# A change to a kernel

A Trainium2 kernel in raw Bass. Each change is traced through the code before it is run; then its result is given, and at the end why.

## The inputs

From the reference program:

~~~python
D_MODEL = 1024
BATCH = 1
SEQ = 256
DEPTH = 2
HEAD_DIM = 64
RWKV_DIM = 3 * D_MODEL // 8
CONV_DIM = D_MODEL // 4
ATTN_DIM = D_MODEL - RWKV_DIM - CONV_DIM
RWKV_HEADS = RWKV_DIM // HEAD_DIM
CONV_GROUPS = CONV_DIM // HEAD_DIM
ATTN_HEADS = ATTN_DIM // HEAD_DIM
DECAY_LORA = 32
ICLR_LORA = 32
VRES_LORA = 16
GATE_LORA = 64
RWKV_IN = 3 * RWKV_DIM + DECAY_LORA + ICLR_LORA + GATE_LORA
CONV_IN = 3 * CONV_DIM
ATTN_IN = 3 * ATTN_DIM
N_IN = RWKV_IN + CONV_IN + ATTN_IN
CONV_WIDTH = 3
DILATED_PATTERNS = ((128, 1), (512, 4), (2048, 16))
ATTN_BLOCK = 128
DIL_SPAN = ATTN_BLOCK * 16
ROPE_THETA = 10000.0
D_FF = 3584
N_EXPERTS = 8
TOP_K = 2
MOE_BLOCK = 128
N_DENSE = (DEPTH + 1) // 2
N_MOE = DEPTH // 2
NORM_EPS = 1e-6
GN_EPS = 64e-5
kernel_name = 'hybrid_rwkv7_shortconv_dilatedattn_moe'
~~~

The reference program's inputs, by name, type and shape:

~~~text
x: float32 [1, 256, 1024]
mix_norm: float32 [2, 1024]
w_in: float32 [2, 1024, 3200]
tshift_mu: float32 [2, 1280]
vres_w_in: float32 [1, 1024, 16]
vres_mu: float32 [1, 16]
vres_v0: float32 [1, 384]
vres_v2: float32 [1, 16, 384]
decay_w0: float32 [2, 384]
decay_w2: float32 [2, 32, 384]
iclr_a0: float32 [2, 384]
iclr_a2: float32 [2, 32, 384]
gate_g2: float32 [2, 64, 384]
k_k: float32 [2, 384]
k_a: float32 [2, 384]
r_k: float32 [2, 6, 64]
ln_x_w: float32 [2, 384]
ln_x_b: float32 [2, 384]
conv_w: float32 [2, 3, 256]
conv_out_norm: float32 [2, 4, 64]
q_norm: float32 [2, 64]
k_norm: float32 [2, 64]
attn_out_norm: float32 [2, 6, 64]
w_o: float32 [2, 1024, 1024]
ffn_norm: float32 [2, 1024]
dense_wg: float32 [1, 1024, 3584]
dense_wu: float32 [1, 1024, 3584]
dense_wd: float32 [1, 3584, 1024]
router: float32 [1, 1024, 8]
moe_wg: float32 [1, 8, 1024, 3584]
moe_wu: float32 [1, 8, 1024, 3584]
moe_wd: float32 [1, 8, 3584, 1024]
~~~

## The kernel

This version passes the check below. Parts that the changes do not touch are left out, as marked.

~~~python
from collections import namedtuple
from contextlib import ExitStack
import numpy as np
import concourse.bass as bass
from concourse import mybir
F32 = mybir.dt.float32
F32R = mybir.dt.float32r
I32 = mybir.dt.int32
U32 = mybir.dt.uint32
U8 = mybir.dt.uint8
ALU = mybir.AluOpType
ACT = mybir.ActivationFunctionType
AX = mybir.AxisListType
P = 128
D = 1024
T = 256
L = 2
KT = D // P
# ... lines 19 to 25 left out
NE = 8
C = 64
NC = T // C
CW = 512
NJ = F // CW
# ... lines 31 to 41 left out
SEL_ROWS = 12
SEL_STEP = 32
SEL_GROUPS = (3, 2)
# ... lines 45 to 52 left out
PARAM_COLS = {}
# ... lines 54 to 57 left out
    PARAM_COLS[_name] = (_at, _n)
    _at += _n
N_PARAM = _at
# ... lines 61 to 95 left out
    put("iota", np.tile(i, (P, 1)))
# ... lines 97 to 120 left out
def decoder_trunk(nc, x, consts, masks, params, lora, vres_v2, w_in, w_tail, w_o, dense_wg, dense_wu, dense_wd,
                  router, gains, moe_wg, moe_wu, moe_wd, out):
    with ExitStack() as ctx:
        def sem(name):
            return ctx.enter_context(nc.semaphore(name))
# ... lines 126 to 130 left out
        spare = ctx.enter_context(nc.sbuf_tensor("spare", [P, EXTRA], F32))
# ... lines 132 to 134 left out
        w_hi = ctx.enter_context(nc.sbuf_tensor("w_hi", [P, PIECES, PIECE], F32R))
        w_lo = ctx.enter_context(nc.sbuf_tensor("w_lo", [P, PIECES, PIECE], F32R))
# ... lines 137 to 141 left out
        psum = ctx.enter_context(nc.psum_tensor("bank", [P, 8, 512], F32))
        bank = [psum[:, b, :] for b in range(8)]
# ... lines 144 to 156 left out
        prm = keep.take(L * N_PARAM)
        lora_w = keep.take(L * RW).rearrange("p (l n) -> p l n", l=L)
        v2w = keep.take(RW)
        router_w = keep.take(KT * NE).rearrange("p (k n) -> p k n", k=KT)
        xT = keep.take(KT * T).rearrange("p (k t) -> p k t", k=KT)
        hT = keep.take(KT * T).rearrange("p (k t) -> p k t", k=KT)
        small = keep.take(320)
# ... lines 164 to 169 stand in the diff
        v_att = keep.take(2 * RW).rearrange("p (b n) -> p b n", b=2)
        v_first = keep.take(NRT * T).rearrange("p (i t) -> p i t", i=NRT)
        w65 = keep.take(NRT * NC * (C + 1)).rearrange("p (i c t) -> p i c t", i=NRT, c=NC)
        QUAD = 2 * NRT * C
# ... lines 174 to 212 left out
        xb = moe.take(KT * C).rearrange("p (k t) -> p k t", k=KT)
# ... lines 214 to 216 left out
        x_tok = moe.take(2 * D).rearrange("p (b d) -> p b d", b=2)
# ... lines 218 to 229 left out
        slot_gates = moe.take(2)
        rank_sums = moe.take(3 * NE)
        act_b = [xT.rearrange("p k t -> p (k t)")[:, n * CW:(n + 1) * CW] for n in range(2)]
        sil_b = [xT.rearrange("p k t -> p (k t)")[:, n * CW:(n + 1) * CW] for n in range(2, 4)]
# ... lines 234 to 239 stand in the diff
        picked = moe.take(2 * NE * NE).rearrange("p (b q e) -> p b q e", b=2, q=NE)
        rank_of = moe.take(2 * NE)
        gain_rows = spare[:, 0:D]
        row_sums = small[:, 166:170]
        pv_tok = small[:, 208:208 + 2 * VRES].rearrange("p (b n) -> p b n", b=2)
# ... lines 245 to 253 left out
        def const(name, rows=P):
            at, n = CONST_COLS[name]
            return cst[0:rows, at:at + n]
        def param(l, name, i=0):
            at = l * N_PARAM + PARAM_COLS[name][0] + i
            return prm[:, at:at + 1]
        def spread(ap, n):
            return ap.rearrange("p (a m) -> p a m", a=1).to_broadcast([ap.shape[0], n, ap.shape[1]])
        def stretch(ap, n):
            return ap.rearrange("p (m a) -> p m a", a=1).to_broadcast([ap.shape[0], ap.shape[1], n])
# ... lines 264 to 289 left out
        ident = const("ident")
        ones = const("ones")
# ... lines 292 to 310 left out
        ss_ready = sem("ss_ready")
        ms_ready = sem("ms_ready")
        rt_ready = sem("rt_ready")
# ... lines 314 to 402 left out
        da_high = sem("da_high")
        da_low = sem("da_low")
        x_ffn = sem("x_ffn")
        logit_done = sem("logit_done")
        pe_turned = sem("pe_turned")
# ... lines 408 to 413 stand in the diff
        rows_out = sem("rows_out")
        gain_in = sem("gain_in")
        router_set = sem("router_set")
        ht_ready = sem("ht_ready")
        hot_ready = sem("hot_ready")
        row_squared = sem("row_squared")
# ... lines 420 to 425 left out
        ga_done = sem("ga_done")
        ga_kept = sem("ga_kept")
        ga_low = sem("ga_low")
        raw_read = sem("raw_read")
        raw_kept = sem("raw_kept")
# ... lines 431 to 501 left out
        slot_of, count_of, before = [], [], []
# ... lines 503 to 558 left out
        def _(sp):
            sp.dma_start(cst[:, 0:2 * P], consts[:, 0:2 * P]).then_inc(ident_in, 16)
            sp.dma_start(x_tok, x.rearrange("(b p) d -> p b d", p=P)).then_inc(x_in, 16)
            sp.dma_start(prm, params).then_inc(params_in, 16)
# ... lines 563 to 640 left out
            def then(ins):
                pool_steps[0] += 1
                ins.then_inc(pool_step, 1)
                pool.wait_ge(pool_step, pool_steps[0])
# ... lines 645 to 707 left out
        def _(pe):
            def mm(out_, lhsT, rhs, start=True, stop=True):
                return pe.matmul(out_, lhsT, rhs, start=start, stop=stop)
# ... lines 711 to 734 left out
            def keep_awake(b, products):
                for _ in range(products):
                    mm(bank[b][:, 0:T], ident, cst[:, 0:T])
# ... lines 738 to 758 left out
            def head_sum(n, tiles, b):
                for t in by_group(n, len(tiles)):
                    r0 = SEL_STEP * group_of(n, t)
                    first = t == min(v for v in range(len(tiles)) if group_of(n, v) == group_of(n, t))
# ... lines 763 to 808 left out
            def project_together(l, ch, mine, us0, hooks):
                for q in range(PIECES):
# ... lines 811 to 815 left out
                    for i in range(2):
# ... lines 817 to 830 left out
                        for m, (kind, n) in enumerate(mine):
                            b, at, _ = bank_place(l, us0 + m)
                            o = bank[b][:, at:at + T]
                            first, final = k == 0 and m % 2 == 0, k == KT - 1
                            if kind == "cm":
                                ws = slice(i * CW + n % 4 * P, i * CW + (n % 4 + 1) * P)
                                last = three(o, w_hi[:, q, ws], w_lo[:, q, ws], h_hi[:, k, :], h_lo[:, k, :],
                                             first, final, skip_group_check=True)
                            else:
                                ws, hs = slice(i * CW + 2 * P, i * CW + 4 * P), slice(n * P, (n + 1) * P)
                                last = three(o, h_hi[:, k, hs], h_lo[:, k, hs], w_hi[:, q, ws], w_lo[:, q, ws],
                                             first, final, skip_group_check=True)
# ... lines 843 to 857 left out
            def out_tile(l, i, ms, final=False):
# ... lines 859 to 861 left out
                for m in ms:
                    ws = slice(m * P, (m + 1) * P)
                    last = three(bank[WO_BANKS[m // 2]][:, m % 2 * T:(m % 2 + 1) * T], w_hi[:, i % 4, ws],
                                 w_lo[:, i % 4, ws], h_hi[:, k, :], h_lo[:, k, :], i == 0 and m % 2 == 0, final,
                                 skip_group_check=True)
# ... lines 867 to 871 left out
            def recurrence(l):
# ... lines 873 to 997 left out
                def state_terms(c, lhs, rhs, start, stop):
                    for h in range(HEADS):
                        e = h % 2 * HD
                        last = pe.matmul(bank[4][e:e + HD, h // 2 * HD:(h // 2 + 1) * HD], token_block(lhs, h, c),
                                         token_block(rhs, h, c), start=start and h < 2, stop=stop,
                                         skip_group_check=True)
                    return last
                def outputs(chunks, lhs, rhs, first):
                    for h in range(HEADS):
                        for c in chunks:
                            q = c % 2 * C
                            last = pe.matmul(bank[(5, 2)[c // 2]][q:q + C, h * HD:(h + 1) * HD], block_of(lhs, h, c),
                                             token_block(rhs, h, c), start=first and h == 0, stop=not first,
                                             skip_group_check=True)
# ... lines 1012 to 1099 left out
            def times_v(l, h):
# ... lines 1101 to 1105 left out
                mm(bank[3][:, 448:512], probs_t[:, 2 * P:3 * P], v_att[:, 1, cols], False, True).then_inc(pv_done, 1)
            def turn_rows(i):
                pe.wait_ge(wo_added, 4 * (L - 1) + i + 1)
# ... lines 1109 to 1130 left out
            for l in range(L):
# ... lines 1132 to 1149 left out
                for u, unit in enumerate(us):
# ... lines 1151 to 1167 left out
                    if at == ("cm", 14):
                        pe.wait_ge(bonus_in, l + 1)
                        for i in range(NRT):
                            last = mm(bank[(4, 7)[i // 2]][:, i % 2 * T:i % 2 * T + T], const("pair"), tmp2[:, i, :])
# ... lines 1172 to 1176 left out
                for j in range(4):
# ... lines 1178 to 1183 left out
                        last.then_inc(pc_free, 2)
                    if j and l:
                        turn_rows(j - 1)
                    elif j:
                        sum_squares(1, 2 * j - 2)
# ... lines 1189 to 1195 stand in the diff
                    keep_awake(2, 1)
                    spread_rms(1)
                    keep_awake(2, 3)
                    def columns(kind, j):
                        if j:
                            pe.wait_ge(ds_done if kind == "g" else da_ready, j)
                        for q in range(4):
                            pe.wait_ge(lo_ready, DENSE0 + 4 * place_of[(kind, j)] + q + 1)
                            for i in range(2):
# ... lines 1205 to 1217 left out
                                for t in range(4):
                                    ws = slice(i * CW + t * P, i * CW + (t + 1) * P)
                                    last_ = three_w(bank[(0 if kind == "g" else 2) + t // 2][:, t % 2 * T:t % 2 * T + T],
                                                    w_hi[:, q, ws], w_lo[:, q, ws], h_hi[:, k, :], h_lo[:, k, :],
                                                    k == 0 and t % 2 == 0, k == KT - 1)
                            last_.then_inc(pc_free, 1)
                    def down_piece(j, q, dts):
                        for dt in dts:
                            ws = slice(dt * P, (dt + 1) * P)
                            last_ = three_w(bank[4 + dt // 2][:, dt % 2 * T:dt % 2 * T + T],
# ... lines 1228 to 1231 left out
                        return last_
# ... lines 1233 to 1237 left out
                    def last_down():
                        down(NJ - 1, range(0, 2))
                        pe.wait_ge(lo_ready, DENSE0 + PIECES_E)
                        for r in range(4):
                            for q in range(2, 4):
                                last_ = down_piece(NJ - 1, q, (2 * r, 2 * r + 1))
                            last_.then_inc(dn_done, 1)
# ... lines 1245 to 1251 left out
                        keep_awake(1, 1)
                        spread_rms(2)
                        keep_awake(1, 2)
                    def three_w(*a):
                        return three(*a, skip_group_check=True)
                    for kind, j in ORDER:
                        if kind == "d" and j == NJ - 1:
                            last_down()
                        elif kind == "d":
# ... lines 1261 to 1276 stand in the diff
                        for b in range(2):
# ... lines 1278 to 1288 stand in the diff
                last_.then_inc(ga_done, 1)
            def slot_pairs(e, rows, at):
                for b in range(2):
                    last_ = mm(bank[7][:, at:at + 2], rows[:, b, :], token_gate[:, b, e, :], b == 0, b == 1)
                last_.then_inc(pairs_done, 1)
            def column_chunk(kind, j, seen):
# ... lines 1295 to 1297 left out
                for q in range(4):
# ... lines 1299 to 1301 left out
                    for i in range(2):
                        k = 2 * q + i
                        ks, cs = slice(k * P, (k + 1) * P), slice(i * CW, (i + 1) * CW)
                        last_ = three(b[:, :], xg_hi[:, ks], xg_lo[:, ks], w_hi[:, q, cs], w_lo[:, q, cs],
                                      k == 0, k == KT - 1)
                    last_.then_inc(pc_free, 1)
            def turn(j, seen):
# ... lines 1309 to 1311 left out
                for i in range(4):
                    last_ = pe.transpose(bank[6][:, i * P:(i + 1) * P], act_b[j % 2][:, i * P:(i + 1) * P], ident)
                last_.then_inc(at_done, 1)
            def down_half(j, q, hf):
                ks, cs = slice(q * P, (q + 1) * P), slice(hf * CW, (hf + 1) * CW)
                return three(bank[4 + hf][:, :], at_hi[:, j % 2, ks], at_lo[:, j % 2, ks],
                             w_hi[:, q, cs], w_lo[:, q, cs], j == 0 and q == 0, j == NJ - 1 and q == 3)
            def down(j, seen):
                pe.wait_ge(at_low, seen.turned_kept + (j + 1))
                for q in range(4):
                    pe.wait_ge(lo_ready, seen.pieces + (MOE0 + 4 * place_of[("d", j)] + q + 1))
                    for hf in range(2):
                        last_ = down_half(j, q, hf)
                    last_.then_inc(pc_free, 1)
# ... lines 1326 to 1335 left out
            def half_columns(j, hf, seen):
# ... lines 1337 to 1341 left out
                for k in range(4 * hf, 4 * hf + 4):
                    for g, w in enumerate(slots):
                        last_ = pe.matmul(bank[j % 2][g * C:(g + 1) * C, :], xb[:, k, :], w[:, k % 4, :],
                                          start=k == 0, stop=k == KT - 1, skip_group_check=True)
                last_.then_inc(raw_read, 2)
            def turn_half(j, seen):
                pe.wait_ge(raw_kept, seen.raws + (j + 1))
                for i in range(4):
                    last_ = pe.transpose(bank[6][:, i * P:(i + 1) * P], raw_b[j % 2][:, i * P:(i + 1) * P], ident)
                last_.then_inc(at_done, 1)
            def down_rows(j, hf, seen):
                i = place_b[("d", j, hf)]
                pe.wait_ge(ring_in[seen.slots[i]], seen.fills + seen.counts[i])
                for q in (2 * hf, 2 * hf + 1):
                    w = half_rows(seen.slots[i])[:, q % 2, :]
                    for g in range(2):
                        last_ = pe.matmul(bank[4][g * C:(g + 1) * C, :], act_t[j % 2][:, q, :],
                                          w[:, g * CW:(g + 1) * CW], start=j == q == 0, stop=j == NJ - 1 and q == 3,
                                          skip_group_check=True)
                last_.then_inc(raw_read, 1)
            def add_up(q, b):
# ... lines 1363 to 1366 left out
                for n, p in enumerate(pending(q)):
                    for hf in range(2):
                        cs = slice(hf * C, (hf + 1) * C)
                        if SEATS[p] == P:
                            last_ = pe.matmul(bank[2 + hf][:, :], to_token[n][:, b, :],
                                              rows_of(p)[:, hf * CW:(hf + 1) * CW], start=False, stop=p == q - 1,
                                              skip_group_check=True)
                        else:
                            last_ = pe.matmul(bank[2 + hf][:, :], to_token[n][cs, b, :], yb[cs, :], start=True,
                                              stop=p == q - 1, skip_group_check=True)
                last_.then_inc(sums_done, 1)
# ... lines 1378 to 1389 left out
            def expert(q):
                seen, after = seen_before(q), seen_before(q + 1)
                if behind_full(q):
# ... lines 1393 to 1395 left out
                    begin(q + 1)
# ... lines 1397 to 1405 left out
                if q + 1 < NE:
                    (gather if SEATS[q + 1] == P else gather_half)(q + 3, hot[(q + 1) % 2])
                if q >= 2:
                    pe.wait_ge(gate_ready, q - 1)
                slot_pairs(q, hot[q % 2], q % 2 * 2)
# ... lines 1411 to 1416 left out
                if q + 1 < NE:
                    begin(q + 1)
                    pe.wait_ge(yg_kept, after.outs)
            def begin(q):
                seen = seen_before(q)
                if SEATS[q] == P:
                    column_chunk("g", 0, seen)
                    column_chunk("u", 0, seen)
                else:
# ... lines 1426 to 1431 stand in the diff
                slot_pairs(e, hot[0], 0)
            def over_pass():
                hots = NE + 2
                over_start(0, hots)
                column_chunk("g", 0, over_seen(0))
                column_chunk("u", 0, over_seen(0))
                with pe.Fori(0, NE - 1) as e:
                    full_chunks(over_seen(e))
                    over_start(e + 1, e + (hots + 1))
                    down(NJ - 1, over_seen(e))
                    column_chunk("g", 0, over_seen(e + 1))
                    column_chunk("u", 0, over_seen(e + 1))
# ... lines 1444 to 1450 stand in the diff
            pe.wait_ge(flag_ready, 1)
            over_full = pe.value_load(flag[0:1, 0:1])
            with pe.If(over_full > 0):
                over_pass()
        @block.scalar
        def _(act):
            steps = [0]
            def then(ins):
                steps[0] += 1
                ins.then_inc(act_step, 1)
                act.wait_ge(act_step, steps[0])
# ... lines 1462 to 1480 left out
            def keep_rows(hf):
                act.wait_ge(pe_turned, hf + 1)
                for b in range(2):
                    act.activation(hT[:, 4 * hf + 2 * b:4 * hf + 2 * b + 2, :].rearrange("p k t -> p (k t)"), bank[ROWS_BANKS[hf][b]][:, :], ACT.Square,
# ... lines 1485 to 1490 stand in the diff
                    between(range(0, 2))
                if n == 1:
                    between(range(0, 1))
                for i in range(KT // tiles):
# ... lines 1495 to 1499 left out
                act.wait_ge(ss_ready, n + 1)
                act.activation(rms, bank[SUM_BANKS[n]][:, 0:2], ACT.Sqrt, bias=eps, scale=1.0 / D).then_inc(rt_ready, 1)
                between(range(2, 3))
            def first_norm():
# ... lines 1504 to 1507 left out
                for b in range(2):
                    last = act.activation(scratch[:, b, :], x_tok[:, b, :], ACT.Square, accum_out=x_sums[:, b:b + 1])
                last.then_inc(ss_ready, 1)
                act.wait_ge(ss_ready, 1)
                act.activation(rms, x_sums, ACT.Sqrt, bias=eps, scale=1.0 / D).then_inc(rt_ready, 1)
# ... lines 1513 to 1523 left out
            def root(n):
                act.wait_ge(hs_rec, n + 1)
                rows = slice(0, SEL_STEP * SEL_GROUPS[n % 2])
                act.activation(head_rn[rows, :], head_rn[rows, :], ACT.Sqrt).then_inc(hs_root, 1)
# ... lines 1528 to 1554 left out
            def recurrence(l):
# ... lines 1556 to 1623 left out
                act.activation(small[:, 96:108], small[:, 96:108], ACT.Sqrt, bias=eps, scale=1.0 / HD).then_inc(on_root, 1)
# ... lines 1625 to 1629 left out
                for i in range(NRT):
                    act.activation(h_hi[:, 5 + i, :], bank[(4, 3)[i // 2]][:, i % 2 * T:i % 2 * T + T], ACT.Identity,
                                   scale=param(l, "out_g", i)).then_inc(att_out, 1)
                act.wait_ge(gn_var, l + 1)
                act.activation(small[:, 64:76], small[:, 64:76], ACT.Sqrt, bias=gn_eps, scale=1.0 / HD).then_inc(gn_root, 1)
# ... lines 1635 to 1646 left out
            def exponentials(l, h):
                a = HEADS * l + h
                act.wait_ge(mx_ready, a + 1)
                for b, cols in enumerate((slice(0, P), slice(P, 3 * P))):
                    pr = probs[a % 2][:, cols]
                    at_ = 2 * (a % 2) + b
# ... lines 1653 to 1675 left out
            for l in range(L):
# ... lines 1677 to 1717 left out
                for kind, n in [("cm", n) for n in (4, 5, 6, 7, 12, 13, 14, 15)]:
                    keep_unit(l, kind, n)
                    if (kind, n) == ("cm", 5):
# ... lines 1721 to 1723 left out
                        act.activation(w65, w65, ACT.Exp, scale=-DECAY).then_inc(w_ready, 1)
# ... lines 1725 to 1730 left out
                if l:
# ... lines 1732 to 1734 left out
                    act.wait_ge(ss_ready, 4)
                    act.activation(rms, rms, ACT.Sqrt, bias=eps, scale=1.0 / D).then_inc(rt_ready, 1)
# ... lines 1737 to 1742 left out
                if l == 0:
# ... lines 1744 to 1758 left out
                    for j in range(1, NJ):
                        dense_split("g", j)
                        dense_high(j - 1)
                        dense_split("u", j)
                        dense_silu(j)
# ... lines 1764 to 1769 stand in the diff
            def write_rows():
                act.wait_ge(sums_added, 2 * combined(NE))
                act.dma_start(out.rearrange("(b p) d -> p b d", p=P), x_tok).then_inc(out_set, 16)
            def gathered(seen):
                for f in range(2):
                    act.wait_ge(ga_done, seen.turned_x + (f + 1))
                    copy(xg_hi[:, f * CW:(f + 1) * CW], bank[1 + 2 * f][:, :]).then_inc(ga_kept, 1)
# ... lines 1777 to 1796 left out
            def keep_out(q, seen, into):
                act.wait_ge(pc_free, seen.pieces + (MOE0 + PIECES_E + PIECES))
                act.wait_ge(gate_ready, seen.pairs + 1)
                for hf in range(2):
                    act.activation(into[:, hf * 512:(hf + 1) * 512], bank[4 + hf][:, :], ACT.Identity,
                                   scale=slot_gates[:, q:q + 1]).then_inc(yg_kept, 1)
            def half_x(seen):
                act.wait_ge(ga_done, seen.turned_x + 1)
                copy(xb.rearrange("p k t -> p (k t)"), bank[1][:, :]).then_inc(ga_kept, 1)
# ... lines 1806 to 1814 left out
            def keep_half_out(q, seen):
                act.wait_ge(raw_read, seen.halves + PER_E)
                act.wait_ge(gate_ready, seen.pairs + 1)
                act.activation(yb, bank[4][:, :], ACT.Identity, scale=slot_gates[:, q:q + 1]).then_inc(yg_kept, 1)
# ... lines 1819 to 1842 left out
            def begin(q):
                if SEATS[q] == P:
                    gathered(seen_before(q))
                    split("g", 0, seen_before(q))
                else:
                    half_x(seen_before(q))
# ... lines 1849 to 1854 left out
            def over_pass():
# ... lines 1856 to 1859 left out
                with act.Fori(0, NE - 1) as e:
                    full_chunks(over_seen(e))
                    gathered(over_seen(e + 1))
                    split("g", 0, over_seen(e + 1))
                    keep_out(0, over_seen(e), yg[0])
                    split("u", 0, over_seen(e + 1))
# ... lines 1866 to 1872 stand in the diff
            act.wait_ge(flag_ready, 1)
            over_full = act.value_load(flag[0:1, 0:1])
            with act.If(over_full > 0):
                over_pass()
        @block.vector
        def _(dve):
            steps = [0]
            def then(ins):
                steps[0] += 1
                ins.then_inc(dve_step, 1)
                dve.wait_ge(dve_step, steps[0])
            TT = dve.tensor_tensor
            TS = dve.tensor_scalar
            STT = dve.scalar_tensor_tensor
            def split_in(l, ch, pieces=range(4)):
                for q in pieces:
                    n = halves[("in", l, ch, q // 2)]
                    dve.wait_ge(hi_ready, IN0[l, ch] + q + 1)
                    TT(w_lo[:, q, :], ring[:, slot_of[n], q % 2 * PIECE:(q % 2 + 1) * PIECE],
                       w_hi[:, q, :].bitcast(F32), ALU.subtract).then_inc(lo_ready, 1)
            def split_out(l, i):
# ... lines 1894 to 1896 left out
                TT(w_lo[:, i % 4, :], ring[:, slot_of[n], k % 2 * PIECE:(k % 2 + 1) * PIECE],
                   w_hi[:, i % 4, :].bitcast(F32), ALU.subtract).then_inc(lo_ready, 1)
            def h_low_part(n, k):
                dve.wait_ge(h_high, KT * n + k + 1)
                TT(h_lo[:, k, :], hT[:, k, :], h_hi[:, k, :].bitcast(F32), ALU.subtract).then_inc(h_low, 1)
            def norm(n, l, gain, between):
                rn = bank[SUM_BANKS[n]][:, T:2 * T]
                dve.wait_ge(rt_ready, n + 1)
                dve.reciprocal(rms, rms).then_inc(ms_ready, 1)
                dve.wait_ge(rn_ready, n + 1)
                for k in range(KT):
                    STT(hT[:, k, :], xT[:, k, :], param(l, gain, k), rn, ALU.mult, ALU.mult).then_inc(h_ready, 1)
# ... lines 1909 to 1914 left out
            def first_norm():
# ... lines 1916 to 1920 left out
                dve.wait_ge(rt_ready, 1)
                dve.reciprocal(rms, rms).then_inc(ms_ready, 1)
# ... lines 1923 to 1947 left out
            def head_factor(n, b, first, second, ops):
                dve.wait_ge(hs_sum, sum(SEL_GROUPS) * (n // 2) + SEL_GROUPS[0] + n % 2 * SEL_GROUPS[1])
                rows = slice(0, SEL_STEP * SEL_GROUPS[n % 2])
                then(TS(head_rn[rows, :], bank[b][rows, 0:T], first, second, *ops))
                dve.reciprocal(head_rn[rows, :], head_rn[rows, :]).then_inc(hs_rec, 1)
            def recurrence(l):
# ... lines 1954 to 2006 left out
                def add_u(c):
# ... lines 2008 to 2012 left out
                    TT(by_parity(u_tok), psum[q:q + C, 6:8, 0:NRT * HD].rearrange("p e (i d) -> p e i d", i=NRT),
                       by_parity(p1), ALU.add).then_inc(u_ready, 1)
# ... lines 2015 to 2022 left out
                dve.reciprocal(conv_rms, conv_rms).then_inc(conv_ready, 1)
# ... lines 2024 to 2032 left out
                for i in range(2):
                    dve.wait_ge(conv_high, 2 * l + i + 1)
                    TT(h_lo[:, 3 + i, :], pT[:, 10 + i, :], h_hi[:, 3 + i, :].bitcast(F32),
                       ALU.subtract).then_inc(y_low, 1)
                dve.wait_ge(on_root, l + 1)
                then(dve.reciprocal(out_ss, out_ss))
                TT(o12, o12, stretch(out_ss, HD), ALU.mult).then_inc(on_ready, 1)
# ... lines 2040 to 2053 left out
                dve.tensor_reduce(var, sq3, AX.X, ALU.add).then_inc(gn_var, 1)
                def att_low(i):
                    dve.wait_ge(att_out, NRT * l + (2, 2, 3)[i])
                    STT(h_lo[:, 5 + i, :], bank[(4, 3)[i // 2]][:, i % 2 * T:i % 2 * T + T], param(l, "out_g", i),
                        h_hi[:, 5 + i, :].bitcast(F32), ALU.mult, ALU.subtract).then_inc(y_low, 1)
# ... lines 2059 to 2080 left out
            def largest_score(l, h):
# ... lines 2082 to 2087 left out
                if h == HEADS - 1:
                    TS(conv_rms, bank[2][:, 3 * P:3 * P + 8], 1.0 / HD, NORM_EPS, ALU.mult, ALU.add).then_inc(conv_kept, 1)
                STT(pr, bank[2][:, 0:3 * P], HD ** -0.5, const("bias"), ALU.mult, ALU.add).then_inc(sc_read, 1)
# ... lines 2091 to 2093 left out
                TS(nmax, nmax, -1.0, None, ALU.mult).then_inc(mx_ready, 1)
            def keep_output(l, h):
                a = HEADS * l + h
                at_ = 2 * (a % 2)
# ... lines 2098 to 2107 left out
            def dense_split(kind, j, pieces=range(4)):
                for q in pieces:
                    n = halves[(kind, 0, j, q // 2)]
                    dve.wait_ge(hi_ready, DENSE0 + 4 * place_of[(kind, j)] + q + 1)
                    TT(w_lo[:, q, :], ring[:, slot_of[n], q % 2 * PIECE:(q % 2 + 1) * PIECE],
                       w_hi[:, q, :].bitcast(F32), ALU.subtract).then_inc(lo_ready, 1)
            def split(kind, j, seen, pieces=range(4)):
                for q in pieces:
# ... lines 2116 to 2118 left out
                    TT(w_lo[:, q, :], raw, w_hi[:, q, :].bitcast(F32), ALU.subtract).then_inc(lo_ready, 1)
# ... lines 2120 to 2123 left out
            for l in range(L):
# ... lines 2125 to 2129 left out
                if l:
                    gain0 = N_PARAM * l + PARAM_COLS["ffn_norm"][0]
                    TT(router_w, router_w, stretch(prm[:, gain0:gain0 + KT], NE), ALU.mult).then_inc(router_set, 1)
# ... lines 2133 to 2158 left out
                TT(qk, qk, spread(const("cos"), 6), ALU.mult).then_inc(rope_ready, 1)
# ... lines 2160 to 2167 left out
                        last = dve.tensor_tensor_scan(w65[:, i, c, 1:C + 1], const("ones")[:, 0:C],
                                                      sig_w[:, i, c * C:(c + 1) * C], 0.0, ALU.mult, ALU.add)
# ... lines 2170 to 2218 left out
                for j in range(4):
# ... lines 2220 to 2224 left out
                    TT(two, two, bank[WO_BANKS[j]][:, :].rearrange("p (k t) -> p k t", k=2), ALU.add).then_inc(
# ... lines 2226 to 2229 left out
                if l == 0:
# ... lines 2231 to 2240 left out
                    def dense_low(j):
                        dve.wait_ge(da_ready, j + 1)
                        dve.wait_ge(da_high, j + 1)
                        TT(da_parts(j)[1], dense_act, da_parts(j)[0].bitcast(F32), ALU.subtract).then_inc(da_low, 1)
# ... lines 2245 to 2257 left out
                    for i in range(4):
                        dve.wait_ge(dn_done, i + 1)
                        TT(xT[:, 2 * i:2 * i + 2, :], xT[:, 2 * i:2 * i + 2, :],
                           bank[4 + i][:, :].rearrange("p (k t) -> p k t", k=2), ALU.add).then_inc(x_ffn, 1)
                    dve.wait_ge(x_ffn, 4)
            def cols(at, n=16):
                return small[:, at:at + n]
            def per(ap):
                return ap.rearrange("p (b e) -> p b e", b=2)
            sel, logits, first, second, cand, gates = (cols(16 * n) for n in range(6))
            top1, top2, at_, g1, g2 = (cols(128 + 2 * n, 2) for n in range(5))
            rank, cmax, rank_first = cols(144), cols(162, 1), cols(164, 2)
            e2 = top_gap
            iota8 = spread(const("iota")[:, 0:NE], 2)
            dve.wait_ge(logit_done, 1)
            then(TS(logits, bank[1][:, 0:16], 1.0, None, ALU.mult))
            def largest(value, hot):
                then(dve.tensor_reduce(value, per(logits), AX.X, ALU.max))
                then(TT(per(cand), per(logits), stretch(value, NE), ALU.not_equal))
# ... lines 2277 to 2309 stand in the diff
                then(TT(rank, others, rank, ALU.subtract))
                then(TT(rank, rank, rank_sums[:, 0:16], ALU.add))
            def order_experts():
                row = const("iota")[:, 0:NE]
                counts = rank_sums[:, 16:24]
                then(STT(load_key, counts, float(NE), row, ALU.mult, ALU.subtract))
                then(TS(load_key[:, 0:1], load_key[:, 0:1], -float(4 * T * NE), None, ALU.add))
                then(TT(ahead_of, spread(load_key, NE), stretch(load_key, NE), ALU.is_gt))
                then(dve.tensor_reduce(places, ahead_of, AX.X, ALU.add))
                then(TT(in_place, spread(places, NE), stretch(const("place"), NE), ALU.is_equal))
            def name_experts():
                row = const("iota")[:, 0:NE]
                then(TT(ahead_of, in_place, spread(row, NE), ALU.mult))
                then(dve.tensor_reduce(places_id, ahead_of, AX.X, ALU.add))
                then(dve.tensor_copy(order_id[:, :], places_id))
                then(TS(room, places, FULL - 0.5, float(P - C), ALU.is_lt, ALU.mult))
                then(TS(room, room, float(C), None, ALU.add))
                then(TT(over_room, rank_sums[:, 16:24], room, ALU.subtract))
                then(dve.tensor_reduce(cmax, over_room, AX.X, ALU.max))
                TS(flag[:, :], cmax, 0.0, None, ALU.is_gt).then_inc(flag_ready, 1)
                dve.wait_ge(flag_ready, 1)
            def in_order(o, ap):
                all_places = in_place.rearrange("p (b q) e -> p b q e", b=1).to_broadcast([P, 2, NE, NE])
                then(TT(picked, all_places,
                        per(ap).rearrange("p b (q e) -> p b q e", q=1).to_broadcast([P, 2, NE, NE]), ALU.mult))
                then(dve.tensor_reduce(o, picked, AX.X, ALU.add))
            def work_out_gates():
                dve.wait_ge(route_exp, 1)
                then(TS(g1, e2, 1.0, None, ALU.add))
# ... lines 2339 to 2345 left out
            def place(q, ready=0):
# ... lines 2347 to 2350 left out
                TT(hot[q % 2].rearrange("p b (h s) -> p b h s", h=2),
                   const("iota")[:, 0:C].rearrange("p (a b s) -> p a b s", a=1, b=1).to_broadcast([P, 2, 2, C]),
                   by_expert(q).rearrange("p (b h s) -> p b h s", h=1, s=1).to_broadcast([P, 2, 2, C]),
                   ALU.is_equal).then_inc(hot_ready, 1)
            def place_full(e, n):
                TT(hot[n], spread(const("iota"), 2), stretch(by_expert(e), P), ALU.is_equal).then_inc(hot_ready, 1)
            def gathered(seen, halves_=range(2)):
                for f in halves_:
                    dve.wait_ge(ga_kept, seen.turned_x + (f + 1))
                    fs = slice(f * CW, (f + 1) * CW)
                    TT(xg_lo[:, fs], bank[1 + 2 * f][:, :], xg_hi[:, fs].bitcast(F32), ALU.subtract).then_inc(ga_low, 1)
            def multiply(j, seen):
# ... lines 2363 to 2366 left out
                TT(act_b[j % 2], sil_b[j % 2], bank[2 + j % 2][:, :], ALU.mult).then_inc(ac_ready, 1)
            def turned(j, seen):
                dve.wait_ge(at_kept, seen.turned_kept + (j + 1))
                TT(at_lo[:, j % 2, :], bank[6][:, :], at_hi[:, j % 2, :].bitcast(F32), ALU.subtract).then_inc(at_low, 1)
# ... lines 2371 to 2415 left out
            def add_sums(q, b):
                dve.wait_ge(sums_done, 2 * combined(q) + b + 1)
                rows = x_tok[:, b, :].rearrange("p (h n) -> p h n", h=2)
                TT(rows, rows, psum[:, 2:4, :], ALU.add).then_inc(sums_added, 1)
# ... lines 2420 to 2436 left out
            def begin(seen):
                gathered(seen)
                split("g", 0, seen)
                split("u", 0, seen)
                split("g", 1, seen)
# ... lines 2442 to 2444 left out
            def place_first():
                TS(token_gate[:, :, :, 0], stretch(const("token"), NE), 1.0, None, ALU.mult)
                dve.wait_ge(ga_done, 1)
# ... lines 2448 to 2523 left out
~~~

## The check

Each version is built for the chip and then run in the instruction-level simulator with its race detector on. The run must end, and the outputs must be finite and agree with the reference within bounds. A version can fail by a data race, a semaphore race, a deadlock, NaN or inf, wrong values, a read of memory that it has not written, or a refusal by the build. The simulator fills memory that was never written with NaN and refuses most reads of bytes that still belong to an earlier tile.

## Change 1, to the kernel above

~~~diff
--- before.py
+++ after.py
@@ -164,6 +164,7 @@
         rms, eps, gn_eps = small[:, 300:302], small[:, 302:303], small[:, 303:304]
         conv_rms = small[:, 304:312]
         x_sums, root_of = small[:, 312:314], small[:, 314:315]
+        first_sel, seat_rms = small[:, 315:317], small[:, 317:318]
         top_gap = small[:, 160:162]
         phase = keep.at
         pT = keep.take(22 * T).rearrange("p (k t) -> p k t", k=22)
@@ -234,6 +235,7 @@
         hot = [moe.take(2 * P).rearrange("p (b s) -> p b s", b=2) for _ in range(2)]
         raw_b = [spare[:, n * CW:(n + 1) * CW] for n in range(2)]
         yb = moe.take(CW)
+        first_rows = act_b[0]
         load_key, places, places_id, room, over_room = (moe.take(NE) for _ in range(5))
         ahead_of = moe.take(NE * NE).rearrange("p (e f) -> p e f", e=NE)
         in_place = moe.take(NE * NE).rearrange("p (q e) -> p q e", q=NE)
@@ -408,6 +410,8 @@
         act_turned = sem("act_turned")
         route_sel = sem("route_sel")
         rank_done = sem("rank_done")
+        rows_kept = sem("rows_kept")
+        seat_ready = sem("seat_ready")
         route_act = sem("route_act")
         route_exp = sem("route_exp")
         flag_ready = sem("flag_ready")
@@ -1189,7 +1193,7 @@
                         sum_squares(1, 2 * j - 1)
                 if l:
                     turn_rows(3)
-                    keep_awake(7, 5)
+                    keep_awake(7, 2)
                 else:
                     sum_squares(1, KT - 2)
                     sum_squares(1, KT - 1)
@@ -1261,16 +1265,42 @@
                             down(j)
                         else:
                             columns(kind, j)
-            sel = small[:, 0:16]
-            pe.wait_ge(route_sel, 1)
-            mm(bank[6][:, 0:8], const("tri"), sel[:, 0:8])
-            mm(bank[6][:, 8:16], const("tri"), sel[:, 8:16], True, False)
-            mm(bank[6][:, 8:16], ones, sel[:, 0:8], False, True)
-            mm(bank[6][:, 16:24], ones, sel[:, 0:8], True, False)
-            mm(bank[6][:, 16:24], ones, sel[:, 8:16], False, True).then_inc(rank_done, 1)
-            keep_awake(7, 1)
+            def first_ranks():
+                pe.wait_ge(route_sel, 1)
+                mm(bank[5][:, 0:1], const("tri"), first_sel[:, 0:1])
+                mm(bank[5][:, 1:2], const("tri"), first_sel[:, 1:2], True, False)
+                mm(bank[5][:, 1:2], ones, first_sel[:, 0:1], False, True).then_inc(rank_done, 1)
+            def gather_first():
+                pe.wait_ge(hot_ready, 1)
+                pe.wait_ge(act_turned, 4)
+                for b in range(2):
+                    for g in range(2):
+                        last_ = pe.matmul(bank[1][g * C:(g + 1) * C, :], hot[0][:, b, 0:C],
+                                          x_tok[:, b, g * CW:(g + 1) * CW], start=b == 0, stop=b == 1,
+                                          skip_group_check=True)
+                pe.wait_ge(ms_ready, 4)
+                for b in range(2):
+                    for g in range(2):
+                        last_ = pe.matmul(bank[5][g * C:(g + 1) * C, 2:3], hot[0][:, b, 0:C], rms[:, b:b + 1],
+                                          start=b == 0, stop=b == 1, skip_group_check=True)
+                last_.then_inc(ga_done, 1)
+                keep_awake(7, 2)
+                pe.wait_ge(rows_kept, 1)
+                for i in range(4):
+                    last_ = pe.transpose(bank[2][:, i * P:(i + 1) * P], first_rows[:, i * P:(i + 1) * P], ident)
+                last_.then_inc(rows_kept, 1)
+                keep_awake(7, 1)
+            def all_ranks():
+                sel = small[:, 0:16]
+                pe.wait_ge(route_sel, 2)
+                mm(bank[5][:, 8:16], const("tri"), sel[:, 0:8])
+                mm(bank[5][:, 16:24], const("tri"), sel[:, 8:16], True, False)
+                mm(bank[5][:, 16:24], ones, sel[:, 0:8], False, True)
+                mm(bank[5][:, 24:32], ones, sel[:, 0:8], True, False)
+                mm(bank[5][:, 24:32], ones, sel[:, 8:16], False, True).then_inc(rank_done, 1)
             def gather(hots, rows):
                 pe.wait_ge(hot_ready, hots)
+                pe.wait_ge(ht_ready, 2)
                 for f in range(2):
                     for i in range(4):
                         k = 4 * f + i
@@ -1278,11 +1308,9 @@
                             last_ = mm(bank[1 + 2 * f][:, i * P:(i + 1) * P], h_tok[:, b, k * P:(k + 1) * P],
                                        rows[:, b, :], b == 0, b == 1)
                     last_.then_inc(ga_done, 1)
-            def gather_half(hots, rows, tokens_ready=False):
+            def gather_half(hots, rows):
                 pe.wait_ge(hot_ready, hots)
                 for k in range(KT):
-                    if tokens_ready and k % 4 == 0:
-                        pe.wait_ge(ht_ready, k // 4 + 1)
                     for b in range(2):
                         last_ = mm(bank[1][:, k * C:(k + 1) * C], h_tok[:, b, k * P:(k + 1) * P],
                                    rows[:, b, 0:C], b == 0, b == 1)
@@ -1426,6 +1454,8 @@
                     pe.wait_ge(ga_kept, seen.turned_x + 1)
                     for hf in range(2):
                         half_columns(0, hf, seen)
+                        if q == hf == 0:
+                            all_ranks()
             def over_start(e, hots):
                 gather(hots, hot[0])
                 pe.wait_ge(gate_ready, over_seen(e).pairs)
@@ -1444,7 +1474,9 @@
                     pe.wait_ge(yg_kept, over_seen(e).outs + 2)
                 full_chunks(over_seen(NE - 1))
                 down(NJ - 1, over_seen(NE - 1))
-            gather_half(1, hot[0], True)
+            first_ranks()
+            keep_awake(7, 2)
+            gather_first()
             begin(0)
             for q in range(NE):
                 expert(q)
@@ -1485,6 +1517,10 @@
                                    accum_out=row_sums[:, 2 * hf + b:2 * hf + b + 1]).then_inc(row_squared, 1)
                 for b in range(2):
                     copy(x_tok[:, b, 512 * hf:512 * (hf + 1)], bank[ROWS_BANKS[hf][b]][:, :]).then_inc(act_turned, 1)
+            def keep_first_rows():
+                act.wait_ge(ga_done, 1)
+                act.wait_ge(seat_ready, 1)
+                act.activation(first_rows, bank[1][:, :], ACT.Identity, scale=seat_rms).then_inc(rows_kept, 1)
             def norm(n, ready, between=None):
                 done, base, tiles = ready
                 if n == 2:
@@ -1764,6 +1800,7 @@
                         dense_split("d", j - 1)
                     dense_high(NJ - 1)
                     dense_split("d", NJ - 1)
+            keep_first_rows()
             act.wait_ge(route_act, 1)
             act.activation(top_gap, top_gap, ACT.Exp).then_inc(route_exp, 1)
             act.activation(root_of, eps, ACT.Silu)
@@ -1866,7 +1903,7 @@
                     silu(0, over_seen(e + 1))
                 full_chunks(over_seen(NE - 1))
                 keep_out(0, over_seen(NE - 1), yg[0])
-            begin(0)
+            act.wait_ge(ht_ready, 2)
             go_on(0)
             for q in range(NE):
                 expert(q)
@@ -2277,33 +2314,51 @@
                 then(STT(per(cand), per(cand), float(NE), iota8, ALU.mult, ALU.add))
                 then(dve.tensor_reduce(at_, per(cand), AX.X, ALU.min))
                 then(TT(per(hot), iota8, stretch(at_, NE), ALU.is_equal))
-            largest(top1, first)
-            then(STT(logits, first, -3e38, logits, ALU.mult, ALU.add))
-            largest(top2, second)
-            TT(sel, first, second, ALU.add).then_inc(route_sel, 1)
-            dve.wait_ge(row_squared, 4)
-            TT(rms, row_sums[:, 0:2], row_sums[:, 2:4], ALU.add).then_inc(ss_ready, 1)
-            then(TT(e2, top2, top1, ALU.subtract))
-            dve.wait_ge(rt_ready, 4)
-            then(dve.reciprocal(rms, rms))
-            TT(e2, e2, rms, ALU.mult).then_inc(route_act, 1)
+            def first_members():
+                then(TT(per(cand), per(logits), stretch(per(logits)[:, :, 0], NE), ALU.is_gt))
+                then(dve.tensor_reduce(at_, per(cand), AX.X, ALU.add))
+                TS(first_sel, at_, 1.5, None, ALU.is_lt).then_inc(route_sel, 1)
+            def first_places():
+                dve.wait_ge(rank_done, 1)
+                then(STT(rank_first, bank[5][:, 0:2], 1.0, first_sel, ALU.add, ALU.mult))
+                STT(hot[0][:, :, 0:C], spread(const("iota")[:, 0:C], 2), 1.0, stretch(rank_first, C), ALU.add,
+                    ALU.is_equal).then_inc(hot_ready, 1)
+            def first_tokens():
+                dve.wait_ge(rows_kept, 2)
+                gains_of = prm[:, N_PARAM * (L - 1) + PARAM_COLS["ffn_norm"][0]:][:, 0:KT]
+                TT(xb.rearrange("p (g i) t -> p i g t", g=2),
+                   bank[2][:, :].rearrange("p (i g t) -> p i g t", i=4, g=2),
+                   gains_of.rearrange("p (g i o) -> p i g o", g=2, o=1).to_broadcast([P, 4, 2, C]),
+                   ALU.mult).then_inc(ga_kept, 1)
             def normal_rows(hf):
                 dve.wait_ge(act_turned, 2 * hf + 2)
                 hs = slice(hf * CW, (hf + 1) * CW)
                 for b in range(2):
                     last = STT(h_tok[:, b, hs], x_tok[:, b, hs], rms[:, b:b + 1], gain_rows[:, hs], ALU.mult, ALU.mult)
                 last.then_inc(ht_ready, 1)
+            first_members()
+            dve.wait_ge(row_squared, 4)
+            TT(rms, row_sums[:, 0:2], row_sums[:, 2:4], ALU.add).then_inc(ss_ready, 1)
+            first_places()
+            dve.wait_ge(rt_ready, 4)
+            dve.reciprocal(rms, rms).then_inc(ms_ready, 1)
+            largest(top1, first)
+            dve.wait_ge(ga_done, 1)
+            dve.tensor_copy(seat_rms, bank[5][:, 2:3]).then_inc(seat_ready, 1)
+            then(STT(logits, first, -3e38, logits, ALU.mult, ALU.add))
+            first_tokens()
+            largest(top2, second)
+            TT(sel, first, second, ALU.add).then_inc(route_sel, 1)
+            then(TT(e2, top2, top1, ALU.subtract))
+            TT(e2, e2, rms, ALU.mult).then_inc(route_act, 1)
             dve.wait_ge(gain_in, 16)
             normal_rows(0)
-            dve.wait_ge(rank_done, 1)
-            then(STT(rank_first, per(bank[6][:, 0:16])[:, :, 0], 1.0, per(sel)[:, :, 0], ALU.add, ALU.mult))
-            STT(hot[0][:, :, 0:C], spread(const("iota")[:, 0:C], 2), 1.0, stretch(rank_first, C), ALU.add,
-                ALU.is_equal).then_inc(hot_ready, 1)
-            TS(rank_sums, bank[6][:, 0:3 * NE], 1.0, None, ALU.mult)
             normal_rows(1)
             def finish_ranks():
                 others = cand
                 counts = rank_sums[:, 16:24].rearrange("p (b e) -> p b e", b=1).to_broadcast([P, 2, NE])
+                dve.wait_ge(rank_done, 2)
+                then(TS(rank_sums, bank[5][:, 8:8 + 3 * NE], 1.0, None, ALU.mult))
                 then(TT(per(others), counts, stretch(const("token"), NE), ALU.add))
                 then(STT(others, rank_sums[:, 0:16], -2.0, others, ALU.mult, ALU.add))
                 then(TT(rank, sel, others, ALU.mult))
~~~

### Trace

1. Hunks in order.
   - Names `first_sel` = small 315:317, `seat_rms` = small 317:318.
   - `first_rows = act_b[0]`, which is columns 0:512 of flattened `xT`.
   - Semaphores `rows_kept`, `seat_ready`.
   - PE: `keep_awake(7, 5)` becomes 2 products. The rank products leave bank 6 and split into `first_ranks` (bank 5, 0:2) and `all_ranks` (bank 5, 8:32). `gather_first` is new (banks 1, 5, 2).
   - `gather` gains a wait on `ht_ready` 2; `gather_half` loses its own.
   - `begin(0)` calls `all_ranks` between its two halves.
   - ACT: `keep_first_rows` is new; the first `begin(0)` becomes a wait on `ht_ready` 2.
   - DVE: reordered, with `first_members`, `first_places`, `first_tokens`; `rank_sums` moves into `finish_ranks`.

2. Space. `small` has 320 columns; `root_of` ends at 315 and the new names end at 318. They are disjoint from `rms` 300:302 and `x_sums` 312:314. No allocation is added.

3. Is the membership of expert 0 right? `cand` = logit > logit of column 0, summed per token; `first_sel` = sum < 1.5. Expert 0 is in the top two exactly when at most one logit exceeds its own, and `largest` gives ties to the smallest index, so the tie case agrees. The logits lack the rms factor, which is positive and common to a token.

4. `first_ranks`. `route_sel` reaches 1 on the TS that writes `first_sel`. Column 0 is tri·sel0; column 1 is tri·sel1 + ones·sel0. The start of column 1 clears the bank's bits but leaves column 0's data. `rank_done` becomes 1. DVE computes (rank+1)·sel and compares it with iota+1, as the removed line did. The `at_` bytes read by the TS are rewritten only in `largest`, after `rank_done` 1, which follows `route_sel` 1.

5. Is bank 5 idle when `first_ranks` writes it? Nothing there waits for `act_turned`, and ACT may still be reading `bank[ROWS_BANKS[1][b]]` in `keep_rows(1)`. `ROWS_BANKS` and `WO_BANKS` are in left-out lines. If `WO_BANKS` held 5, `turn_rows(3)` waits `wo_added` for the last add before PE goes on. Whether `ROWS_BANKS` holds 5 the printed lines do not show; this stays a residual risk.

6. `gather_first`. It waits `hot_ready` 1, so DVE has read the logits in bank 1 (a `then`) and bank 5 columns 0:2 (a `then` before the STT). It waits `act_turned` 4, so all four copies into `x_tok` have landed and every ROWS bank has been read. Outputs are bank 1 partitions 0:64 (g=0) and 64:128 (g=1). The two groups are open together but sit in different quadrants, and the Trainium skill's PSUM page says `first_mm` clears by bank and quadrant. The same holds for bank 5 column 2. Operands are F32 with K=128, M=64.

7. Is `rms` the inverse by then? The fourth `ss_ready` comes from the TT, ACT takes the root (`rt_ready` 4), and DVE's reciprocal raises `ms_ready`. Earlier increments are `first_norm` 1 and two `norm` calls, so this is 4, matching PE's wait. The reciprocal lost its `then`; the next DVE readers are `TT(e2, e2, rms)` and `normal_rows`, both after DVE waits `ga_done` 1, which PE raises after `ms_ready` 4. That closes the same-engine read.

8. `seat_rms`. DVE copies bank 5 column 2 after `ga_done` 1; ACT waits `ga_done` 1 and `seat_ready` 1, then writes `first_rows` from bank 1. The target is `xT`: PE's transposes and logit products precede `ga_done` in PE order. Empty seats get 0·0, finite. PE meanwhile touches only bank 7, so no bank is shared.

9. `rows_kept`. ACT makes 1; PE waits 1, does four transposes into bank 2 and makes 2; DVE waits 2. PE's increment cannot come before ACT's, so neither wait can be met by another increment. Bank 2 was last available to `keep_rows`, closed by `act_turned` 4.

10. Layout. Column i·128+g·64+t of bank 2 holds x[t, g·512+i·128+p], k = 4g+i. `xb` viewed "p (g i) t -> p i g t" has shape [P,4,2,64], as do the bank view and the gains broadcast; gain index 4g+i is k. One PSUM input, one SBUF input: legal on VectorE. `ga_kept` becomes 1, which `begin(0)` awaits. The former ACT increment from `half_x` is gone, so the count is not doubled; the next ACT increment follows `ga_done` 2, raised by PE after it has passed `ga_kept` 1.

11. `all_ranks`. PE runs half 0 of `half_columns(0, ...)` in bank 0, waits `route_sel` 2, writes bank 5 columns 8:32, then half 1. Could this cycle? DVE reaches `route_sel` 2 after `ga_done` 1 and `rows_kept` 2, both raised before `begin(0)`. `finish_ranks` waits `rank_done` 2, needing only PE's half 0 and its ring slots. The DMA program for those slots is left out; expert 0 is fixed at q=0, so its load does not need `order_id`. DVE's wait for `gain_in` is unchanged.

12. Bank 5 overwrites. Column 2 is read before `seat_ready`, hence before `rows_kept` 1 and `all_ranks`. Columns 8:32 are read with a `then` in `finish_ranks`; the next writer is a full expert's `down`, which needs `hot_ready` increments later on DVE. `turn_half(0)` uses bank 6, no longer read for ranks.

13. `h_tok` and `gain_rows`. `gather` waits `ht_ready` 2. For a half gather at q=1 the wait is `hot_ready` 4, raised by DVE after `normal_rows(1)`, and ScalarE/VectorE queues are strict FIFO by the skill. `raw_b` overlays `gain_rows`; ACT used to be held by `ga_done` 1 and is now held by `ht_ready` 2 before `go_on(0)`, which closes that overwrite.

14. ACT cycle check. `keep_first_rows` needs PE and DVE steps that precede any need of ACT's exponent; `route_act` comes after `first_tokens`; `ht_ready` 2 needs `act_turned` 4, already made. `TT(sel)` has no `then`, but its next DVE reader follows `rank_done` 2.

15. Weighing. No printed line yields a fault. The riskiest new access is the unguarded write of bank 5 in `first_ranks` against ACT's row reads, and the left-out bank table decides it. The riskiest printed access is ACT's write over `xT`, closed by `act.wait_ge(ga_done, 1)`. The forecast is a pass, with a bank race as the leading alternative.

Verdict before the run: it passes the check (chance of passing: 73 in 100).

### Result

The version passed the check. It also gave the right result on a Trainium2 chip.

## Why change 1 passed

A near version failed with a data race:

~~~text
RaceCondition: Single-core race (core 0)
WRITE(spare) without proper synchronization with prior op READ(spare) which is DVE instruction #618, but this WRITE is only synchronized with DVE instructions through #616.
Prior Instruction I-16833 : DVE TensorScalarPtr out=[dt.float32@arena_set+17162:[[26220, 128], [1, 512]]] in=[dt.float32@arena_set+15114:[[26220, 128], [1, 512]], dt.float32@arena_set+8439:[[26220, 128], [1, 1]], dt.float32@spare_set:[[3072, 128], [1, 512]]] op0=AluOpType.mult reverse0=False op1=AluOpType.mult reverse1=False apply_transpose=False is_tensor_scalar_addr=False is_scalar_tensor_tensor=True is_tensor_tensor_scan=False negate_second_output=False  update:S[ht_ready]++1
[cut]
~~~

From that version to this one:

~~~diff
--- before.py
+++ after.py
@@ -1904,4 +1904,5 @@
                 full_chunks(over_seen(NE - 1))
                 keep_out(0, over_seen(NE - 1), yg[0])
+            act.wait_ge(ht_ready, 2)
             go_on(0)
             for q in range(NE):
~~~

The easiest place to break is the `spare` buffer. `gain_rows = spare[:, 0:D]` is read by `normal_rows`, and `raw_b` lies over the same columns (0:512 and 512:1024).

In the kernel before the change, ACT reached `go_on(0)` through `begin(0)`. `half_x` there waits `ga_done` 1, which PE raised only after both `ht_ready` waits in `gather_half(1, hot[0], True)`. The change raises `ga_done` 1 from `gather_first`, which reads `x_tok`, not `h_tok`. DVE itself waits for it before `normal_rows(0)`, so it no longer shows that the gains were read. ACT's latest DVE order would then be `route_act` 1.

The near version shows this. Its message names the spare READ as a TensorScalarPtr that updates `ht_ready` and takes 512 columns from the start of `spare`. That is the last STT of `normal_rows(0)`, #618. The WRITE is ordered only through #616, likely the `route_act` multiply just before the two STTs. The writer is not named; likely it is ACT's write to `raw_b[0]` under `go_on(0)`.

The one added line, `act.wait_ge(ht_ready, 2)`, orders ACT behind both `normal_rows` calls. The rule that decides comes from the message and the code: a write over reused bytes must be ordered after their last reader. The chip run of this version was correct; the near version on a chip is not run.

The trace in hindsight. The forecast was right. Step 13 decided it: it names the `raw_b` over `gain_rows` overlay, the lost cover of `ga_done` 1 and the new wait on `ht_ready` 2. Step 15, however, ranked the write over `xT` as the riskiest printed access, while the near version failed on `spare`. Steps 5 and 9 rested on left-out bank tables, and step 11 on left-out DMA code. The pass settles the bank 5 doubt of step 5 for the simulator's detector, and shows no hang over the ring slots in that run. The writes to `raw_b` stand in left-out lines, so step 13 inferred them from the name and from `turn_half`.

To carry over. When a semaphore's increment moves to an earlier producer, list every engine that waited on it and every overlaid buffer that the old chain protected, and find the new wait that orders each reuse after the last reader.
